# A change to a kernel

A Trainium2 kernel in raw Bass. Each change is traced through the code before it is run; then its result is given, and at the end why.

## The inputs

From the reference program:

~~~python
D_MODEL = 1024
BATCH = 1
SEQ = 512
DEPTH = 2
CHUNK = 64
Q_BLOCK = 128
N_A_LAYERS = DEPTH // 2
N_B_LAYERS = DEPTH - N_A_LAYERS
A_HEADS = 8
A_HEAD_DIM = D_MODEL // (2 * A_HEADS)
B_HEADS = 16
B_HEAD_DIM = D_MODEL // B_HEADS
LEFT_CHUNKS = 8
BAND_CHUNKS = LEFT_CHUNKS + 1
MAX_REL_DIST = 256
D_FF = -(-8 * D_MODEL // (3 * 256)) * 256
ROPE_THETA = 10000.0
LN_EPS = 1e-5
SUBLN_EPS = 1e-5
DEEPNORM_ALPHA = (2 * DEPTH) ** 0.25
DEEPNORM_BETA = (8 * DEPTH) ** -0.25
N_META = 16
EPS = 1e-6
HG_HEADS = 4
HG_DIM = 128
HG_WIDTH = HG_HEADS * HG_DIM
RET_HEADS = 4
RET_DK = 32
RET_DV = 64
RET_QK_WIDTH = RET_HEADS * RET_DK
RET_V_WIDTH = RET_HEADS * RET_DV
ROPE_BASE = 10000.0
LRU_WIDTH = 256
LRU_BLOCKS = 4
LRU_BLOCK = LRU_WIDTH // LRU_BLOCKS
LRU_CONV = 4
LRU_C = 8.0
D_MIX = HG_WIDTH + RET_V_WIDTH + LRU_WIDTH
IN_COLS = sum(IN_SIZES)
IN_SPLITS = tuple(int(s) for s in np.cumsum(IN_SIZES)[:-1])
D_FF_2 = 2816
FFN_CONV = 3
_drawn_inputs = setup_inputs
def setup_inputs(seed=0):
    out = dict(first_inputs(seed))
    for name, value in second_inputs(seed + 1).items():
        if name != "x":
            out[name + "_2"] = value
    return out
def setup_inputs(seed=0):
    import zlib
    import numpy as np
    out = dict(_drawn_inputs(seed))
    spreads = {}
    factors = {'a_subln_g': 4.776,
     'b_rel_bias': 4.545,
     'hg_lb_logits_2': 8.0,
     'hg_norm_g_2': 4.875,
     'ret_norm_g_2': 6.869,
     'lru_gate_a_b_2': 64.0,
     'lru_gate_i_b_2': 33.25,
     'norm_ffn_g_2': 2.955,
     'ffn_conv_b_2': 5.587,
     'final_norm_g_2': 8.014,
     'lru_conv_b_2': 5.985}
    for name, (base, spread) in spreads.items():
        noise = np.random.default_rng([zlib.crc32(name.encode()), seed]).standard_normal(out[name].shape)
        drawn = base * np.exp(spread * noise) if base else spread * noise
        out[name] = __import__('jax').numpy.asarray(drawn.astype(out[name].dtype))
    for name, factor in factors.items():
        out[name] = (out[name] * factor).astype(out[name].dtype)
    return out
~~~

## The kernel

This version passes the check below. Parts that the changes do not touch are left out, as marked.

~~~python
import math
from contextlib import ExitStack
import numpy as np
import concourse.bass as bass
from concourse import mybir
D = 1024
T = 528
META = 16
FF = 2816
NF = FF // 128
ALPHA = 4.0 ** 0.25
RAW = 2
NS = 3
# ... lines 14 to 26 left out
    u, at = 3, 0
    for i, (name, slots) in enumerate(MIXER_TILES):
# ... lines 29 to 31 left out
def unit_plan():
    plan, first = [], {}
    def cols(name, c, nk=8, k0=0):
        plan.append((name, k0, nk, c, 128))
    def wide(name, c):
        plan.append((name, 0, 4, c, 256))
        plan.append((name, 4, 4, c, 256))
    def ffn(stage, win, wout):
        first[stage] = len(plan)
        for m in range(NF):
            cols(win, 128 * m)
            cols(win, FF + 128 * m)
        first[stage + "d"] = len(plan)
        for m in range(8):
            for k0, nk in ((0, 8), (8, 8), (16, 6)):
                cols(wout, 128 * m, nk, k0)
    first["a"] = len(plan)
    for g in range(4):
        for part in (0, 1):
# ... lines 51 to 59 stand in the diff
        for j in range(2):
            cols("b_q", 256 * g + 128 * j)
# ... lines 62 to 70 stand in the diff
        first[f"m{l}"] = len(plan)
        for c in (512, 0, 1536):
            cols(w, c)
        for name, _ in MIXER_TILES:
            c = mixer_column(name)
            if name in WIDE:
                wide(w, c)
            else:
                cols(w, c)
        first[f"mo{l}"] = len(plan)
        for m in range(8):
            cols(f"m_out{l}", 128 * m)
        ffn(f"g{l}", f"g_in{l}", f"g_out{l}")
    return plan, first
def param_columns():
    at, n = {}, 0
# ... lines 87 to 89 left out
        at[name] = n
# ... lines 91 to 106 left out
    def wait_ge(self, sem, value):
        if self.passed.get(id(sem), 0) < value:
            self.engine.wait_ge(sem, value)
            self.passed[id(sem)] = value
    def up(self, *event):
        self.n += 1
        if self.counts.counted:
            assert self.counts.value[event] == (self.sem, self.n), event
        else:
            assert event not in self.counts.value, event
            self.counts.value[event] = (self.sem, self.n)
        return self.sem, 1
# ... lines 119 to 123 left out
class Weave:
    def __init__(self, slots, *works):
        self.works = [[w, n / slots, 0.0] for w, n in works]
    def slot(self):
        for w in self.works:
            w[2] += w[1]
            while w[2] >= 0.999:
                w[2] -= 1.0
                next(w[0], None)
    def finish(self):
        left = [w[0] for w in self.works]
        while left:
            left = [w for w in left if next(w, self) is not self]
class Threads:
    def __init__(self, *works):
        self.works = [[w, n, s0, s1, 0] for w, n, s0, s1 in works]
        self.at = 0
    def slot(self):
        self.at += 1
        for w in self.works:
            due = (self.at - w[2]) * w[1] // (w[3] - w[2])
            while w[4] < min(due, w[1]):
                w[4] += 1
                next(w[0], None)
    def slots(self, n):
        for _ in range(n):
            self.slot()
    def finish(self):
        for w in self.works:
            for _ in w[0]:
                pass
def mixer_threads(hgrn, lru, ret_scores, ret_values, lru_gate, ret_gate):
    return Threads((lru(), 10, 30, 94), (hgrn(0), 16, 1, 57), (hgrn(1), 16, 54, 102), (hgrn(2), 16, 98, 146), (hgrn(3), 16, 145, 193),
                   (ret_scores(), 6, 112, 142), (ret_values(), 8, 157, 185), (ret_gate(), 3, 182, 197), (lru_gate(), 3, 188, 206))
def one(b):
    return [(512 * b, META, T)]
def two(p):
    a = 1024 * p + 248
    return [(a, 0, 264), (a + 264, 264, T)]
# ... lines 163 to 169 stand in the diff
    return [(a, b) for a, b in ((c0, min(c1, 264)), (max(c0, 264), c1)) if a < b]
HV = [(META, 264), (264, T)]
def tokens(s):
    first = (META - 2 if s == 6 else META) if s >= 6 else 0
    return [(first, 264), (264, T)]
def pair_of(p, s):
    return [(1024 * p + 248 + a, a, b) for a, b in tokens(s)]
HALF_BANK = {(6, 0): 3, (7, 0): 4, (6, 1): 5, (7, 1): 6}
# ... lines 178 to 181 left out
def in_bank(b, c0, c1):
    return 512 * b + c0 - META, c0, c1
NAT = [(META + 128 * i, META + 128 * i + 128) for i in range(4)]
NAT5 = [(0, META)] + NAT
def build(nc, wts, xT, mT, pp, cst, cstm, tA, tR, causal, biasT, gates, out, spill):
    F = mybir.dt.float32
    R = mybir.dt.float32r
# ... lines 189 to 192 left out
    plan, first = unit_plan()
# ... lines 194 to 196 left out
    with ctx:
# ... lines 198 to 201 left out
        X = sb("X", [128, 8, T])
        XH = sb("XH", [128, 8, T], R)
        XL = sb("XL", [128, 8, T], R)
# ... lines 205 to 209 left out
        rstd = sb("rstd", [128, T])
# ... lines 211 to 217 left out
        AH = [sb(f"AH{i}", [128, 4, 512], R, ph) for i in range(2)]
        AL = [sb(f"AL{i}", [128, 4, 512], R, ph) for i in range(2)]
        VN = sb("VN", [128, 4, 512], F, ph)
        OH = sb("OH", [128, 8, 512], R, ph)
        OL = sb("OL", [128, 8, 512], R, ph)
        cosA = sb("cosA", [128, 2, 512], F, ph)
# ... lines 224 to 229 stand in the diff
        VB = sb("VB", [128, 4, 512], F, ph)
# ... lines 231 to 236 stand in the diff
        SQ = sb("SQ", [128, 6, T], F, ph)
        ph.close()
        GHH = sb("GHH", [128, NF, T], R, ph)
        GHL = sb("GHL", [128, NF, T], R, ph)
        ph.close()
        GH = sb("GH", [128, 8, T], R, ph)
# ... lines 243 to 252 left out
        S = sb("S", [128, 4, 128], F, ph)
# ... lines 254 to 270 left out
        pe_done, act_done, dve_done, pool_done = (semaphore(n + "_done") for n in ("pe", "act", "dve", "pool"))
# ... lines 272 to 280 left out
        at = Counts()
# ... lines 282 to 291 left out
        C1 = slice(META, T)
# ... lines 293 to 296 left out
        def bank(b, n=512):
            return P[:, 512 * b:512 * b + n]
# ... lines 299 to 318 left out
        def sp_program(nc, e):
# ... lines 320 to 322 left out
            for c in range(NU // 2):
# ... lines 324 to 327 left out
                while swaps and swaps[0][0] + NS <= 2 * (c - RAW) + 1:
                    _, g, n = swaps.pop(0)
# ... lines 330 to 398 left out
        def pe_program(nc, e):
            pe.begin(e)
            free = {b: [] for b in range(8)}
            def take(*banks):
                for b in banks:
                    for event in free[b]:
                        pe.wait_ge(*at(*event))
            def give(banks, *events):
                for b in banks:
                    free[b] = events
            def part(u, k, segs, xh, xl, kx, c0, start, stop, loose=False):
                s = u % NS
                for i, (wb, xb) in enumerate(((WL, xh), (WH, xl), (WH, xh))):
                    for a, x0, x1 in segs:
                        ins = nc.tensor.matmul(P[:, a:a + x1 - x0], wb[:, s, 128 * k:128 * k + 128],
                                               xb[:, kx, x0 - c0:x1 - c0], start=start and i == 0, stop=stop and i == 2,
                                               skip_group_check=loose)
                return ins
# ... lines 417 to 469 left out
            def tile(u, region, xh, xl, slot=None, c0=0):
                pe.wait_ge(*at("wlo", u))
                for k in range(8):
                    ins = part(u, k, region, xh, xl, k, c0, k == 0, k == 7)
                    if k < 7 and slot:
                        slot(k)
                ins.then_inc(*pe.up("unit", u))
                if slot:
                    slot(7)
# ... lines 479 to 498 left out
            def values_of(layer, g, u, slot):
                pe.wait_ge(*at("wlo", u))
                pe.wait_ge(*at("wlo", u + 1))
                for b in range(2):
                    take(b)
                    for k in range(8):
                        for n in range(2):
                            c0, c1 = NAT[2 * b + n]
# ... lines 507 to 511 left out
                        if b == 1 and k == 3:
                            ins.then_inc(*pe.up("unit", u))
                        elif k == 7:
                            ins.then_inc(*pe.up(*(("unit", u + 1) if b else ("vhalf", layer, g))))
# ... lines 516 to 522 left out
            def pair_a(p):
# ... lines 524 to 552 left out
                for lane in range(2):
# ... lines 554 to 561 left out
                    ins.then_inc(*pe.up("apv", p, lane))
                    give((b0 + 1,), ("anorm", p, lane))
                    yield
                for lane in range(2):
# ... lines 566 to 568 left out
                    nc.tensor.matmul(bank(b0), ones_head, tmp[lane][:, 0:512], start=True, stop=True).then_inc(*pe.up("ams", p, lane))
                    give((b0,), ("aln", p, lane))
                    yield
            def layer_a():
                U = first["a"]
                for g in range(4):
                    work = Weave(48, (pair_a(g - 1), 26)) if g else Weave(48)
                    def slot(k):
                        work.slot()
                    if g == 0:
                        early(U, [one(0), one(1), one(2)])
                        for n in range(3):
                            give((n,), ("qraw", 0, n))
                        pe.wait_ge(c_loaded, 16)
                        pe.wait_ge(*at("mask3"))
                    for n in range(3 if g == 0 else 0, 4):
                        b = bank_a(g, n)
                        take(b)
                        tile(U + 6 * g + n, one(b), XH, XL, slot)
# ... lines 588 to 610 stand in the diff
                    take(b)
                    pe.wait_ge(*at("msum", s, 7 - last))
                    ones_sum(ones_mean, rstd, [seg], True, False)
                    for m in range(8 - last, 8):
                        pe.wait_ge(*at("res", s, m, hf))
                        ins = ones_sum(ones_mean, X[:, m, :], [seg], False, m == 7)
# ... lines 617 to 657 left out
                def between(phase, k):
                    if s == 3:
                        if phase == 0 and k in (1, 2):
                            var(1, 2 * k + 2, 2 * k + 3)
                        elif phase == 1 and k % 4 == 3:
                            sums(1, *range(k - 3, k + 1))
                    elif phase == 0:
                        if k == 2:
                            mean(1)
                        elif k >= 4:
                            var(1, 2 * k - 8, 2 * k - 7)
                return between
            def finish_tile(u, region, xh, xl, ks, xev, c0):
                for i, k in enumerate(ks):
                    pe.wait_ge(*at(*xev, k))
# ... lines 673 to 685 stand in the diff
                    u = U + 3 * m + i
                    pe.wait_ge(*at("wlo", u))
                    for k in range(nk):
                        if m == 0:
                            pe.wait_ge(*at(ev, l, kt))
                        ins = part(u, k, r, hh, hl, kt, c0, kt == 0, kt == NF - 1)
                        kt += 1
                    ins.then_inc(*pe.up("unit", u))
            def feed_forward(l, between):
                U = first[f"f{l}"]
                early_one(U, 1 + 2 * l, between)
                for n in range(2 * NF):
                    b = n % 4
                    if n >= 3:
                        take(b)
                        tile(U + n, one(b), XH, XL)
# ... lines 702 to 705 left out
            def group_b(g):
# ... lines 707 to 726 left out
                def values(lane):
# ... lines 728 to 736 left out
                    ins.then_inc(*pe.up("bpv", g, lane))
# ... lines 738 to 749 left out
            def layer_b(between):
# ... lines 751 to 754 left out
                work = Threads()
                def slot(k):
                    work.slot()
                for g in range(4):
# ... lines 759 to 764 left out
                    work = Threads((group_b(g), 33, 3, attention_steps(g)))
                    values_of(1, g, U + 6 * g + 4, slot)
                return work
            def residual(s, tiles, us, xh, xl):
                last = len(us)
# ... lines 770 to 797 left out
            def hgrn(l, h):
# ... lines 799 to 856 left out
                for j in range(4):
                    c0 = META + 128 * j
# ... lines 859 to 923 left out
            def ret_values(l):
# ... lines 925 to 936 left out
                for n in range(2):
# ... lines 938 to 945 left out
                    for j in range(4):
                        c0 = META + 128 * j
# ... lines 948 to 977 left out
            def mixer(l, between):
# ... lines 979 to 985 left out
                def slot(k):
                    works.slot()
# ... lines 988 to 997 left out
                def tiles(m, r):
                    if m < 2:
                        finish_tile(UO + m, r, GH, GL, (6, 7), ("gl", l), 0)
                    else:
                        tile(UO + m, r, GH, GL)
                free[0] = free[1] = free[2] = free[3] = []
                return residual(ver, tiles, ((UO + 6,), (UO + 7,)), GH, GL)
            def conv_glu(l, between):
                U = first[f"g{l}"]
                early_two(U, 5 + 2 * l, between)
                for n in range(2 * NF):
                    p = n % 4
                    if n >= 3:
                        take(2 * p, 2 * p + 1)
                        tile(U + n, pair_of(p, 4 + 2 * l), XH, XL)
                    give((2 * p, 2 * p + 1), ("conv", l, n))
                UD = first[f"g{l}d"]
# ... lines 1015 to 1021 stand in the diff
            rest = feed_forward(1, rest)
            for l in range(2):
                rest = mixer(l, rest)
                rest = conv_glu(l, rest)
        def act_program(nc, e):
            act.begin(e)
            done = [0]
            def high_half(a):
                nc.scalar.activation(WH[:, 0, a:a + 512], raw[:, 0, a:a + 512], ACT.Copy).then_inc(*act.up(*(("whi", 0) if a else ("whi0",))))
            def highs(upto):
                while done[0] <= min(upto, NU - 1):
                    u = done[0]
                    done[0] += 1
                    a = length(u - 1) if u % 2 else 0
                    act.wait_ge(raw_loaded[u // 2 % RAW], 16 * (u // 2 // RAW + 1))
                    if u >= NS:
                        act.wait_ge(*at("unit", u - NS))
                    nc.scalar.activation(WH[:, u % NS, 0:length(u)], raw[:, u // 2 % RAW, a:a + length(u)], ACT.Copy
                                         ).then_inc(*act.up("whi", u))
            def pair_a(p):
                for n in range(10):
                    i, lane = n // 2, n % 2
                    b0, ke = 2 + 2 * lane, 128 * (n // 2 + 1)
                    if n < 8:
                        s = stats(lane, i)
                        act.wait_ge(*at("amax", p, n))
                        if n >= 4:
                            act.wait_ge(*at("at", p, n - 4))
                        elif p:
                            act.wait_ge(*at("at", p - 1, n + 4))
                        nc.scalar.activation(pr(lane, i, 0)[:, 0:ke], bank(b0, ke), ACT.Exp, bias=s[:, 0:1], accum_out=s[:, 2:3]
                                             ).then_inc(*act.up("aexp0", p, n))
                        nc.scalar.activation(pr(lane, i, 1)[:, 0:ke], bank(b0 + 1, ke), ACT.Exp, bias=s[:, 1:2], accum_out=s[:, 3:4]
                                             ).then_inc(*act.up("aexp", p, n))
                    yield
                    if n >= 2:
                        i = (n - 2) // 2
                        act.wait_ge(*at("at", p, n - 2))
                        if p:
                            act.wait_ge(*at("apv", p - 1, lane))
                        nc.scalar.activation(turned(aTs[lane], i),
                                             bank(6, 128 * i + 128).rearrange("p (j c) -> p j c", c=128), ACT.Copy
                                             ).then_inc(*act.up("aT", p, n - 2))
                    yield
                for lane in range(2):
                    act.wait_ge(*at("apv", p, lane))
                    if p:
                        act.wait_ge(*at("ol", 2 * p - 2 + lane))
                    nc.scalar.activation(tmp[lane][:, 0:512], bank(3 + 2 * lane), ACT.Square).then_inc(*act.up("osq", p, lane))
                    yield
                for lane in range(2):
                    act.wait_ge(*at("ams", p, lane))
                    nc.scalar.activation(tmp[lane][:, 0:512], bank(2 + 2 * lane), ACT.Ln, bias=eps5).then_inc(*act.up("aln", p, lane))
                    act.wait_ge(*at("aln", p, lane))
                    nc.scalar.activation(tmp[lane][:, 0:512], tmp[lane][:, 0:512], ACT.Exp, scale=-0.5).then_inc(*act.up("ars", p, lane))
                    yield
                for lane in range(2):
                    act.wait_ge(*at("anorm", p, lane))
                    nc.scalar.activation(OH[:, 2 * p + lane, :], tmp[lane][:, 0:512], ACT.Copy).then_inc(*act.up("oh", 2 * p + lane))
                    yield
            def layer_a():
# ... lines 1083 to 1093 left out
                for g in range(4):
                    work = Weave(48, (pair_a(g - 1), 26)) if g else Weave(48)
# ... lines 1096 to 1120 left out
            def layer_norm(s, ver, units, last):
# ... lines 1122 to 1192 left out
            def root_again(s, hf):
# ... lines 1194 to 1197 left out
                nc.scalar.activation(rstd[:, a:b], rstd[:, a:b], ACT.Exp, scale=-0.5).then_inc(*act.up("rstd", s, hf))
            def feed(s, m, hf):
                a, b = tokens(s)[hf]
                act.wait_ge(*at("rnm", s, m, hf))
                nc.scalar.activation(XH[:, m, a:b], tmp[m % 4][:, a:b], ACT.Copy).then_inc(*act.up("xh", s + 1, m, hf))
            def feed_forward(l):
                U = first[f"f{l}"]
                for n in range(2 * NF):
# ... lines 1206 to 1210 left out
                    act.wait_ge(*at("unit", U + n))
                    if n % 2 == 0:
                        if m >= 4:
                            act.wait_ge(*at("hl", l, m - 4))
                        nc.scalar.activation(tmp[m % 4][:, 0:512], bank(n % 4), ACT.Silu).then_inc(*act.up("silu", l, m))
# ... lines 1216 to 1227 left out
            def group_b(g):
                for n in range(10):
# ... lines 1230 to 1238 left out
                    for hf in range(2):
                        if n >= 2:
                            i, lane = (n - 2) // 2, n % 2
                            act.wait_ge(*at("bt", g, n - 2, hf))
                            if g:
                                act.wait_ge(*at("bpv", g - 1, lane))
# ... lines 1245 to 1248 left out
                for lane in range(2):
                    act.wait_ge(*at("bpv", g, lane))
                    nc.scalar.activation(OH2[:, 2 * g + lane, :], bank(3 + 2 * lane), ACT.Copy).then_inc(*act.up("oh2", 2 * g + lane))
                    yield
            def layer_b():
                U = first["b"]
                nc.scalar.preload_act_table_set("natural_log_exp_and_others")
                work = Threads()
                for g in range(4):
                    for n in range(4):
                        if g or n == 3:
                            work.slots(8)
                        if g == 0 and n == 0:
                            highs(U + NS)
                        act.wait_ge(*at("unit", U + 6 * g + n))
                        if g >= 2:
                            act.wait_ge(*at("bs", g - 2, 7))
                        nc.scalar.activation(BH[g % 2][:, n, :], bank(bank_a(g, n)), ACT.Copy, scale=0.125 if n < 2 else 1.0
                                             ).then_inc(*act.up("bh", g, n))
                        highs(U + 6 * g + n + NS)
                    work.finish()
                    work = Threads((group_b(g), 33, 3, attention_steps(g)))
                    if g >= 2:
                        act.wait_ge(*at("bpv", g - 2, 1))
                    vc = 256 * (g % 2)
                    for b in range(2):
                        work.slots(8)
                        act.wait_ge(*(at("unit", U + 6 * g + 5) if b else at("vhalf", 1, g)))
# ... lines 1277 to 1289 stand in the diff
                for m, us in enumerate(units[:8 - last]):
                    for u in us:
                        highs(u + NS)
                    act.wait_ge(*at("res", s, m))
                    if m == 0:
                        nc.scalar.activation(rstd[:, a0:], X[:, 0, a0:], ACT.Square).then_inc(*act.up("xsq", s, 0))
                    else:
                        if m >= 5:
                            act.wait_ge(*at("ssum", s, m - 4))
                        nc.scalar.activation(tmp[m % 4][:, a0:], X[:, m, a0:], ACT.Square).then_inc(*act.up("xsq", s, m))
                top = units[7 - last][-1] + NS
                def square(m, hf):
                    a, b = tokens(s)[hf]
                    act.wait_ge(*at("res", s, m, hf))
                    act.wait_ge(*at("ssum", s, m - 4))
                    nc.scalar.activation(tmp[m % 4][:, a:b], X[:, m, a:b], ACT.Square).then_inc(*act.up("xsq", s, m, hf))
# ... lines 1306 to 1326 left out
            def hgrn(l, h):
# ... lines 1328 to 1338 left out
                pb = bank(4).rearrange("p (j c) -> p j c", c=128)
# ... lines 1340 to 1428 left out
            def mixer(l):
# ... lines 1430 to 1457 left out
                def rg(u, p, n):
                    act.wait_ge(*at("unit", u))
                    act.wait_ge(*at("la5", l, 1))
                    nc.scalar.activation(rgate[n], pair_bank(p), ACT.Silu).then_inc(*act.up("rg", l, n))
                def ly(u, p, n):
                    act.wait_ge(*at("unit", u))
                    act.wait_ge(*at("hp", l, 3, -1))
                    nc.scalar.activation(tmp[n], pair_bank(p), ACT.Gelu_apprx_tanh).then_inc(*act.up("ly", l, n))
                def wide(name, u, p, slots):
                    dst, c = {"v0": (VI, 0), "v1": (VI, 256), "rv": (VR, 0)}[name]
                    for j, (b, n) in enumerate(((2 * p, 1), (2 * (1 - p), 0), (2 * p + 1, 3))):
                        works.slots(4 if j == 1 else 8)
                        act.wait_ge(*(at("unit", u + 1) if j == 2 else at(name, l, "part", j)))
# ... lines 1471 to 1495 left out
            def conv_glu(l):
                U = first[f"g{l}"]
                a0, a1 = tokens(4 + 2 * l)[0][0], tokens(5 + 2 * l)[0][0]
                for n in range(2 * NF):
# ... lines 1500 to 1505 left out
                    act.wait_ge(*at("unit", U + n))
# ... lines 1507 to 1519 left out
            for k in (0, 2, 4, 6):
                nc.scalar.dma_start(X[:, k, C1], xT[:, k, :]).then_inc(x_loaded[k], 16)
# ... lines 1522 to 1526 left out
            for k in range(8):
                act.wait_ge(x_loaded[k], 16)
                nc.scalar.activation(XH[:, k, C1], X[:, k, C1], ACT.Copy).then_inc(*act.up("xh", 0, k))
                if k == 2:
                    high_half(512)
            highs(2)
# ... lines 1533 to 1543 stand in the diff
                conv_glu(l)
        def v_psum(n):
            b = n // 2
            return P[:, 512 * b + 256 * (n % 2):512 * b + 256 * (n % 2) + 256]
        def dve_program(nc, e):
            dve.begin(e)
            done = [0]
            def lows(upto):
                while done[0] <= min(upto, NU - 1):
                    u = done[0]
                    done[0] += 1
                    a = length(u - 1) if u % 2 else 0
                    dve.wait_ge(*at("whi", u))
                    nc.vector.tensor_tensor(WL[:, u % NS, 0:length(u)], raw[:, u // 2 % RAW, a:a + length(u)],
                                            WH[:, u % NS, 0:length(u)].bitcast(F), ALU.subtract).then_inc(*dve.up("wlo", u))
            def lam():
# ... lines 1560 to 1570 left out
                nc.vector.tensor_scalar(small[:, 2:3], small[:, 2:3], -LAM_INIT, None, ALU.add).then_inc(*dve.up("lam5"))
            def pair_a(p):
                def largest(n):
                    i, lane = n // 2, n % 2
                    b0, ke = 2 + 2 * lane, 128 * (n // 2 + 1)
                    both = P[:, 512 * b0:512 * b0 + 1024].rearrange("p (m c) -> p m c", m=2)[:, :, 0:ke]
                    dve.wait_ge(*at("as", p, n))
                    nc.vector.tensor_reduce(stats(lane, i)[:, 0:2], both, AX.X, ALU.max, negate=True).then_inc(*dve.up("amax", p, n))
                def difference(n):
                    i, lane = n // 2, n % 2
                    ke, s = 128 * (n // 2 + 1), stats(n % 2, n // 2)
                    q = pr(lane, i, 0)[:, 0:ke]
                    dve.wait_ge(*at("aexp", p, n))
                    nc.vector.reciprocal(s[:, 4:6], s[:, 2:4]).then_inc(*dve.up("ar", p, n))
                    dve.wait_ge(*at("ar", p, n))
                    nc.vector.tensor_tensor(s[:, 3:4], s[:, 5:6], small[:, 2:3], ALU.mult).then_inc(*dve.up("ar1", p, n))
                    nc.vector.tensor_scalar(q, q, s[:, 4:5], None, ALU.mult).then_inc(*dve.up("asc", p, n))
                    dve.wait_ge(*at("asc", p, n))
                    nc.vector.scalar_tensor_tensor(q, pr(lane, i, 1)[:, 0:ke], s[:, 3:4], q, ALU.mult, ALU.add).then_inc(*dve.up("adiff", p, n))
                for n in range(10):
                    if n < 8:
                        largest(n)
                    yield
                    if 1 <= n < 9:
                        difference(n - 1)
                    yield
                yield
                yield
                for lane in range(2):
                    dve.wait_ge(*at("ars", p, lane))
                    nc.vector.scalar_tensor_tensor(tmp[lane][:, 0:512], bank(3 + 2 * lane), small[:, 3:4], tmp[lane][:, 0:512],
                                                   ALU.mult, ALU.mult).then_inc(*dve.up("anorm", p, lane))
                    yield
                for lane in range(2):
                    h = 2 * p + lane
                    dve.wait_ge(*at("oh", h))
                    nc.vector.tensor_tensor(OL[:, h, :], tmp[lane][:, 0:512], OH[:, h, :].bitcast(F), ALU.subtract
                                            ).then_inc(*dve.up("ol", h))
                    yield
            def layer_a():
                U = first["a"]
                def rotate(g, n):
# ... lines 1613 to 1618 left out
                    nc.vector.tensor_tensor(q, q, r, ALU.add).then_inc(*dve.up("rope", g, n))
# ... lines 1620 to 1624 left out
                for g in range(4):
                    work = Weave(48, (pair_a(g - 1), 26)) if g else Weave(48)
                    for k in range(0 if g else 24, 48):
                        work.slot()
                        if k % 8 == 2 and k < 40:
                            lows(U + 6 * g + k // 8 - 1 + NS)
                        for n, at_k in enumerate(rope_slots(g)):
                            if k == at_k:
                                rotate(g, n)
                            elif k == at_k + 3:
                                low_part(g, n)
# ... lines 1636 to 1660 stand in the diff
                    a, b = HV[hf]
                    x, pb = X[:, m, a:b], bank(HALF_BANK[m, hf])[:, a - META:b - META]
                    dve.wait_ge(*(at("unit", tiles[m][-1]) if hf else at("uh", s, m)))
                    if s in (0, 2):
                        nc.vector.scalar_tensor_tensor(x, XH[:, m, a:b].bitcast(F), float(ALPHA), pb, ALU.mult, ALU.add
                                                       ).then_inc(*dve.up("reshi", s, m, hf))
                        dve.wait_ge(*at("reshi", s, m, hf))
                        nc.vector.scalar_tensor_tensor(x, XL[:, m, a:b].bitcast(F), float(ALPHA), x, ALU.mult, ALU.add
                                                       ).then_inc(*dve.up("res", s, m, hf))
                    else:
                        dve.wait_ge(*at("xs", s // 2, m))
                        nc.vector.scalar_tensor_tensor(x, x, float(ALPHA), pb, ALU.mult, ALU.add).then_inc(*dve.up("res", s, m, hf))
                def centre(hf, *ms):
                    a, b = HV[hf]
                    pb = bank(mean_bank(s, hf))[:, a - META:b - META]
                    for m in ms:
                        dve.wait_ge(*at("mean", s, hf))
                        nc.vector.tensor_tensor(X[:, m, a:b], X[:, m, a:b], pb, ALU.subtract).then_inc(*dve.up("cen", s, m, hf))
                def normal(m, hf):
                    a, b = HV[hf]
                    dve.wait_ge(*at("rsl", s, hf))
                    if m >= 4:
                        dve.wait_ge(*(at("xf", s, m - 4, hf) if s == 3 else at("xl", ver, m - 4, hf)))
                    if s == 3:
                        nc.vector.tensor_tensor(tmp[m % 4][:, a:b], X[:, m, a:b], rstd[:, a:b], ALU.mult).then_inc(*dve.up("nrm", s, m, hf))
# ... lines 1686 to 1688 left out
                def split(m, hf):
                    a, b = HV[hf]
                    dve.wait_ge(*at("xh", ver, m, hf))
                    nc.vector.scalar_tensor_tensor(XL[:, m, a:b], tmp[m % 4][:, a:b], par("ln_b", p0 + m), XH[:, m, a:b].bitcast(F),
                                                   ALU.add, ALU.subtract).then_inc(*dve.up("xl", ver, m, hf))
# ... lines 1694 to 1775 left out
            def decays(l):
# ... lines 1777 to 1808 left out
                nc.vector.tensor_scalar(d, c, 1.0 / 17, 1.0 / 15, ALU.mult, ALU.add).then_inc(*dve.up("dk", l, 7))
                for i, n in enumerate((13, 11, 9, 7, 5, 3, 1)):
# ... lines 1811 to 1813 left out
                    nc.vector.tensor_scalar(d, d, 1.0 / n, None, ALU.add).then_inc(*dve.up("dk", l, 9 + 2 * i))
# ... lines 1815 to 1817 left out
                nc.vector.scalar_tensor_tensor(d, d, 2.0, a, ALU.mult, ALU.add).then_inc(*dve.up("dk", l, 23))
# ... lines 1819 to 1821 left out
            def group_b(g):
                def biased(n):
# ... lines 1824 to 1835 left out
                    nc.vector.tensor_tensor(both, P[:, 512 * b0:512 * b0 + 1024].rearrange("p (h c) -> p h c", h=2)[:, :, 0:ke],
                                            TM[:, 2 * lane:2 * lane + 2, 512 - ke:512], ALU.add).then_inc(*dve.up("badd", g, n))
                    dve.wait_ge(*at("badd", g, n))
                    nc.vector.tensor_reduce(s[:, 0:2], both, AX.X, ALU.max, negate=True).then_inc(*dve.up("bmax", g, n))
# ... lines 1840 to 1864 left out
            def layer_b():
                U = first["b"]
                def low_part(g, n):
                    dve.wait_ge(*at("bh", g, n))
                    nc.vector.scalar_tensor_tensor(BL[g % 2][:, n, :], bank(bank_a(g, n)), 0.125 if n < 2 else 1.0,
                                                   BH[g % 2][:, n, :].bitcast(F), ALU.mult, ALU.subtract
                                                   ).then_inc(*dve.up("bl", g, n))
                lows(U + NS)
                for n in range(3):
                    low_part(0, n)
                lows(U + 2 + NS)
                for g in range(4):
                    work = Threads((group_b(g), 33, 3, attention_steps(g)))
                    for k in range(attention_steps(g)):
                        work.slot()
                        if k == 1:
                            low_part(g, 3)
                        elif k == 4:
# ... lines 1883 to 1899 stand in the diff
                    for u in us[:-1]:
                        lows(u + NS)
                    dve.wait_ge(*at("unit", us[-1]))
                    if s % 2 == 0:
                        dve.wait_ge(x_back[m], 16 * (s // 2 - 1))
                    nc.vector.tensor_tensor(X[:, m, a0:], X[:, m, a0:], pair_bank(m % 3)[:, a0:], ALU.add).then_inc(*dve.up("res", s, m))
                    if m:
                        dve.wait_ge(*at("xsq", s, m))
                        nc.vector.tensor_tensor(rstd[:, a0:], rstd[:, a0:], tmp[m % 4][:, a0:], ALU.add).then_inc(*dve.up("ssum", s, m))
                    lows(us[-1] + NS)
                top = tiles[7 - last][-1] + NS
                def res(m, hf):
                    a, b = tokens(s)[hf]
                    dve.wait_ge(*(at("unit", tiles[m][-1]) if hf else at("uh", s, m)))
# ... lines 1914 to 1916 left out
                    nc.vector.tensor_tensor(X[:, m, a:b], X[:, m, a:b], P[:, o:o + b - a], ALU.add).then_inc(*dve.up("res", s, m, hf))
# ... lines 1918 to 1929 left out
            def hgrn(l, h):
                lbv = lbvs[l]
                Q, K, A, B = Qs[h % 2], hK, hA, hB
                def prep(lev):
                    b, sz, c0 = lev % 2, 1 << lev, 0 if lev < 4 else META
# ... lines 1935 to 2160 left out
            def conv_glu(l):
                U = first[f"g{l}"]
                a0, a1 = tokens(4 + 2 * l)[0][0], tokens(5 + 2 * l)[0][0]
                for n in range(2 * NF):
# ... lines 2165 to 2173 left out
                    nc.vector.scalar_tensor_tensor(y[:, a0 + 1:T], p[:, a0:T - 1], w(1), y[:, a0 + 1:T], ALU.mult, ALU.add).then_inc(*dve.up("conv1", l, n))
                    dve.wait_ge(*at("conv1", l, n))
                    nc.vector.scalar_tensor_tensor(y[:, a0 + 2:T], p[:, a0:T - 2], w(0), y[:, a0 + 2:T], ALU.mult, ALU.add).then_inc(*dve.up("conv", l, n))
# ... lines 2177 to 2187 left out
            def low_half(a):
                dve.wait_ge(*(at("whi", 0) if a else at("whi0")))
                nc.vector.tensor_tensor(WL[:, 0, a:a + 512], raw[:, 0, a:a + 512], WH[:, 0, a:a + 512].bitcast(F), ALU.subtract
                                        ).then_inc(*dve.up(*(("wlo", 0) if a else ("wlo0",))))
            low_half(0)
            done[0] = 1
            for k in range(8):
                dve.wait_ge(x_loaded[k], 16)
                dve.wait_ge(*at("xh", 0, k))
                nc.vector.tensor_tensor(XL[:, k, C1], X[:, k, C1], XH[:, k, C1].bitcast(F), ALU.subtract).then_inc(*dve.up("xl", 0, k))
                if k == 2:
                    low_half(512)
# ... lines 2200 to 2210 stand in the diff
                conv_glu(l)
        programs = (pe_program, act_program, dve_program, pool_program, sp_program)
        blank = Blank()
        for program in programs:
            program(blank, blank)
        at.counted = True
        block = ctx.enter_context(nc.Block())
        @block.sync
        def _(e):
            sp_program(nc, e)
        @block.gpsimd
        def _(e):
            pool_program(nc, e)
        @block.scalar
        def _(e):
            act_program(nc, e)
        @block.vector
        def _(e):
            dve_program(nc, e)
        @block.tensor
        def _(e):
# ... lines 2232 to 2267 left out
def pack_weights(w):
    plan, _ = unit_plan()
# ... lines 2270 to 2272 left out
        for name, k0, nk, c0, n in plan[2 * c:2 * c + 2]:
# ... lines 2274 to 2277 left out
def pack_params(p):
    at, n = param_columns()
# ... lines 2280 to 2282 left out
    def tiles(a):
        return a.reshape(-1, 128).T
# ... lines 2285 to 2337 left out
~~~

## The check

Each version is built for the chip and then run in the instruction-level simulator with its race detector on. The run must end, and the outputs must be finite and agree with the reference within bounds. A version can fail by a data race, a semaphore race, a deadlock, NaN or inf, wrong values, a read of memory that it has not written, or a refusal by the build. The simulator fills memory that was never written with NaN and refuses most reads of bytes that still belong to an earlier tile.

## Change 1, to the kernel above

~~~diff
--- before.py
+++ after.py
@@ -51,9 +51,17 @@
             for j in range(2):
                 cols("a_qkv", 1024 * part + 256 * g + 128 * j)
         wide("a_qkv", 2048 + 256 * g)
-    first["ao"] = len(plan)
-    for m in range(8):
-        cols("a_o", 128 * m)
+    def output(stage, w):
+        first[stage] = len(plan)
+        for m in (0, 1):
+            cols(w, 128 * m, 6)
+        for m in (2, 3, 4):
+            cols(w, 128 * m)
+        for m in (0, 1):
+            cols(w, 128 * m, 2, 6)
+        for m in (5, 6, 7):
+            cols(w, 128 * m)
+    output("ao", "a_o")
     ffn("f0", "f_in0", "f_out0")
     first["b"] = len(plan)
     for g in range(4):
@@ -62,9 +70,7 @@
         for j in range(2):
             cols("kv", 256 * g + 128 * j)
         wide("kv", 1024 + 256 * g)
-    first["bo"] = len(plan)
-    for m in range(8):
-        cols("b_o", 128 * m)
+    output("bo", "b_o")
     ffn("f1", "f_in1", "f_out1")
     for l in range(2):
         w = f"m_in{l}"
@@ -163,7 +169,11 @@
 def rope_slots(g):
     return (15, 23, 31, 39) if g else (30, 32, 34, 39)
 def attention_steps(g):
-    return 34 if g == 3 else 48
+    return 46 if g == 3 else 48
+def tile_order(s):
+    return (2, 3, 4, 0, 1, 5, 6, 7) if s in (0, 2) else range(8)
+def whole_bank(s, i):
+    return i + 2 if s in (0, 2) and i in (3, 4) else ln_bank(s, i)
 def ln_bank(s, m):
     return (0, 1, 2 if s else 7)[m % 3]
 def segments(c0, c1):
@@ -224,6 +234,7 @@
         qraw = [sb(f"qraw{i}", [128, 512], F, ph) for i in range(2)]
         qswap = [sb(f"qswap{i}", [128, 512], F, ph) for i in range(2)]
         aTs = [sb(f"aT{i}", [128, 1664], F, ph) for i in range(2)]
+        OA = [VN[:, 2 * n:2 * n + 2, 0:256] for n in range(2)]
         ph.close()
         BH = [sb(f"BH{i}", [128, 4, 512], R, ph) for i in range(2)]
         BL = [sb(f"BL{i}", [128, 4, 512], R, ph) for i in range(2)]
@@ -231,6 +242,7 @@
         OH2 = sb("OH2", [128, 8, 512], R, ph)
         OL2 = sb("OL2", [128, 8, 512], R, ph)
         aTB = [[sb(f"aTB{i}{j}", [128, 1664], F, ph) for j in range(2)] for i in range(2)]
+        OB = [VB[:, 2 * n:2 * n + 2, 0:256] for n in range(2)]
         ph.close()
         HH = sb("HH", [128, NF, 512], R, ph)
         HL = sb("HL", [128, NF, 512], R, ph)
@@ -588,23 +600,28 @@
                         give((b,), ("qraw", g, n))
                     values_of(0, g, U + 6 * g + 4, slot)
                     work.finish()
-            def out_first(u, work, xh, xl, ks, regions, xev, c0):
+            def out_first(u, work, xh, xl, ks, regions, xev, c0, s=None, alone=0):
                 for n, r in enumerate(regions):
                     pe.wait_ge(*at("wlo", u + n))
-                    take(*{a // 512 for a, _, _ in r})
+                    banks = {a // 512 for a, _, _ in r}
+                    take(*banks)
                     for i, k in enumerate(ks):
                         pe.wait_ge(*at(*xev, k))
-                        part(u + n, k, r, xh, xl, k, c0, i == 0, False)
+                        whole = n < alone and i == len(ks) - 1
+                        ins = part(u + n, k, r, xh, xl, k, c0, i == 0, whole)
+                        if whole:
+                            ins.then_inc(*pe.up("unit", u + n))
+                            give(banks, ("part", s, n))
                         work.slot()
                 work.finish()
             def layer_norm(s, tiles, us, xh, xl, c0):
                 last = len(us)
-                for m in range(8 - last):
-                    b = ln_bank(s, m)
-                    if m >= 3:
+                for i in range(8 - last):
+                    b = whole_bank(s, i)
+                    if i >= 3:
                         take(b)
-                    tiles(m, one(b))
-                    give((b,), ("res", s, m))
+                    tiles(i, one(b))
+                    give((b,), ("res", s, tile_order(s)[i]))
                 def mean(hf):
                     b = mean_bank(s, hf)
                     seg = in_bank(b, *HV[hf])
@@ -673,13 +690,18 @@
                     ins = part(u, k, region, xh, xl, k, c0, False, i == len(ks) - 1)
                 ins.then_inc(*pe.up("unit", u))
             def out_and_norm(s, u, work, oh, ol, ev):
-                out_first(u, work, oh, ol, range(6), [one(ln_bank(s, m)) for m in range(3)], (ev,), META)
-                def tiles(m, r):
-                    if m < 3:
-                        finish_tile(u + m, r, oh, ol, (6, 7), (ev,), META)
+                out_first(u, work, oh, ol, range(6), [one(0), one(1)] + [one(ln_bank(s, i)) for i in range(3)], (ev,), META, s, 2)
+                def tiles(i, r):
+                    if i < 3:
+                        finish_tile(u + 2 + i, r, oh, ol, (6, 7), (ev,), META)
+                    elif i < 5:
+                        pe.wait_ge(*at("wlo", u + 2 + i))
+                        for k in range(2):
+                            ins = part(u + 2 + i, k, r, oh, ol, 6 + k, META, k == 0, k == 1)
+                        ins.then_inc(*pe.up("unit", u + 2 + i))
                     else:
-                        tile(u + m, r, oh, ol, c0=META)
-                return layer_norm(s, tiles, ((u + 6,), (u + 7,)), oh, ol, META)
+                        tile(u + 2 + i, r, oh, ol, c0=META)
+                return layer_norm(s, tiles, ((u + 8,), (u + 9,)), oh, ol, META)
             def down(U, m, r, hh, hl, ev, l, c0):
                 kt = 0
                 for i, nk in enumerate((8, 8, 6)):
@@ -1015,7 +1037,7 @@
                 return residual(5 + 2 * l, lambda m, r: down(UD, m, r, GHH, GHL, "ghl", l, 0), (range(UD + 21, UD + 24),), GHH, GHL)
             warm_up()
             layer_a()
-            rest = out_and_norm(0, first["ao"], Weave(18, (pair_a(3), 26)), OH, OL, "ol")
+            rest = out_and_norm(0, first["ao"], Weave(30, (pair_a(3), 26)), OH, OL, "ol")
             rest = feed_forward(0, rest)
             work = layer_b(rest)
             rest = out_and_norm(2, first["bo"], work, OH2, OL2, "ol2")
@@ -1277,13 +1299,13 @@
                         for n in (2 * b, 2 * b + 1):
                             nc.scalar.activation(VB[:, n, vc:vc + 256], v_psum(n), ACT.Copy).then_inc(*act.up("v", 1, g, n))
                     highs(U + 6 * g + 5 + NS)
-                work.slots(18)
+                output_tail(first["bo"], work)
+            def output_tail(U, work):
+                for k in range(30):
+                    work.slot()
+                    if k in (6, 12):
+                        highs(U + k // 6 - 1 + NS)
                 work.finish()
-            def tail(slots, work):
-                w = Weave(slots, work)
-                for _ in range(slots):
-                    w.slot()
-                w.finish()
             def residual(s, units, last):
                 a0 = tokens(s)[0][0]
                 nc.scalar.preload_act_table_set("natural_log_exp_and_others")
@@ -1533,11 +1555,11 @@
             act.wait_ge(c_loaded, 16)
             act.wait_ge(p_loaded, 16)
             layer_a()
-            tail(18, (pair_a(3), 26))
-            layer_norm(0, 1, range(first["ao"], first["ao"] + 6), 2)
+            output_tail(first["ao"], Weave(30, (pair_a(3), 26)))
+            layer_norm(0, 1, range(first["ao"] + 2, first["ao"] + 8), 2)
             feed_forward(0)
             layer_b()
-            layer_norm(2, 3, range(first["bo"], first["bo"] + 6), 2)
+            layer_norm(2, 3, range(first["bo"] + 2, first["bo"] + 8), 2)
             feed_forward(1)
             for l in range(2):
                 mixer(l)
@@ -1636,25 +1658,34 @@
                     work.finish()
                 lows(U + 23 + NS)
             def layer_norm(s, ver, tiles, last):
-                for m, us in enumerate(tiles[:8 - last]):
+                order = tile_order(s)
+                for i, us in enumerate(tiles[:8 - last]):
+                    m, pb = order[i], bank(whole_bank(s, i))
                     for u in us[:-1]:
                         lows(u + NS)
                     dve.wait_ge(*at("unit", us[-1]))
-                    if s in (0, 2):
-                        nc.vector.scalar_tensor_tensor(X[:, m, C1], XH[:, m, C1].bitcast(F), float(ALPHA), bank(ln_bank(s, m)),
-                                                       ALU.mult, ALU.add).then_inc(*dve.up("reshi", s, m))
+                    if s in (0, 2) and i == 2:
+                        lows(us[-1] + NS)
+                    if s in (0, 2) and m < 2:
+                        dve.wait_ge(*at("partlo", s, m))
+                        halves = "p (a c) -> p a c"
+                        nc.vector.tensor_tensor(X[:, m, C1].rearrange(halves, c=256), (OB if s else OA)[m], pb.rearrange(halves, c=256),
+                                                ALU.add).then_inc(*dve.up("res", s, m))
+                    elif s in (0, 2):
+                        nc.vector.scalar_tensor_tensor(X[:, m, C1], XH[:, m, C1].bitcast(F), float(ALPHA), pb, ALU.mult, ALU.add
+                                                       ).then_inc(*dve.up("reshi", s, m))
                         dve.wait_ge(*at("reshi", s, m))
                         nc.vector.scalar_tensor_tensor(X[:, m, C1], XL[:, m, C1].bitcast(F), float(ALPHA), X[:, m, C1],
                                                        ALU.mult, ALU.add).then_inc(*dve.up("res", s, m))
                     else:
                         dve.wait_ge(*at("xs", s // 2, m))
-                        nc.vector.scalar_tensor_tensor(X[:, m, C1], X[:, m, C1], float(ALPHA), bank(ln_bank(s, m)),
-                                                       ALU.mult, ALU.add).then_inc(*dve.up("res", s, m))
-                    if m:
-                        dve.wait_ge(*at("res", s, m))
-                        nc.vector.tensor_tensor(rstd[:, C1], X[:, 0, C1] if m == 1 else rstd[:, C1], X[:, m, C1], ALU.add
-                                                ).then_inc(*dve.up("msum", s, m))
+                        nc.vector.scalar_tensor_tensor(X[:, m, C1], X[:, m, C1], float(ALPHA), pb, ALU.mult, ALU.add
+                                                       ).then_inc(*dve.up("res", s, m))
                     lows(us[-1] + NS)
+                    for n in (range(1, 5) if i == 4 else (i,) if i > 4 else ()) if s in (0, 2) else (i,) if i else ():
+                        dve.wait_ge(*at("res", s, order[n]))
+                        nc.vector.tensor_tensor(rstd[:, C1], X[:, order[0], C1] if n == 1 else rstd[:, C1], X[:, order[n], C1], ALU.add
+                                                ).then_inc(*dve.up("msum", s, n))
                 top = tiles[7 - last][-1] + NS
                 p0 = 16 * (s // 2) + 8 * (s % 2)
                 def res(m, hf):
@@ -1883,17 +1914,33 @@
                             lows(U + 6 * g + 3 + NS)
                         elif g == 3 and k == 18:
                             lows(U + 23 + NS)
+                        elif g == 3 and k in (23, 29):
+                            partial(2, first["bo"], (k - 16) // 6 - 1)
+                        elif g == 3 and k in (24, 30):
+                            lows(first["bo"] + (k - 16) // 6 - 1 + NS)
                         elif g < 3 and k > 16:
                             if k % 8 == 1 and k > 17:
                                 low_part(g + 1, k // 8 - 3)
                             elif k % 8 == 2:
                                 lows(U + 6 * g + 3 + k // 8 + NS)
                     work.finish()
-            def tail(slots, work):
-                w = Weave(slots, work)
-                for _ in range(slots):
-                    w.slot()
-                w.finish()
+            def partial(s, U, n):
+                parts, halves = OB if s else OA, "p (a c) -> p a c"
+                dve.wait_ge(*at("unit", U + n))
+                dve.wait_ge(*at("bpv" if s else "apv", 2, 1))
+                nc.vector.scalar_tensor_tensor(parts[n], XH[:, n, C1].bitcast(F).rearrange(halves, c=256), float(ALPHA),
+                                               bank(n).rearrange(halves, c=256), ALU.mult, ALU.add).then_inc(*dve.up("part", s, n))
+                dve.wait_ge(*at("part", s, n))
+                nc.vector.scalar_tensor_tensor(parts[n], XL[:, n, C1].bitcast(F).rearrange(halves, c=256), float(ALPHA), parts[n],
+                                               ALU.mult, ALU.add).then_inc(*dve.up("partlo", s, n))
+            def output_tail(U, work):
+                for k in range(30):
+                    work.slot()
+                    if k in (7, 13):
+                        partial(0, U, k // 6 - 1)
+                    elif k in (8, 14):
+                        lows(U + k // 6 - 1 + NS)
+                work.finish()
             def residual(s, tiles, last, g0):
                 a0 = tokens(s)[0][0]
                 for m, us in enumerate(tiles[:8 - last]):
@@ -2200,11 +2247,11 @@
             lows(2)
             lam()
             layer_a()
-            tail(18, (pair_a(3), 26))
-            layer_norm(0, 1, [(first["ao"] + m,) for m in range(8)], 2)
+            output_tail(first["ao"], Weave(30, (pair_a(3), 26)))
+            layer_norm(0, 1, [(first["ao"] + 2 + i,) for i in range(8)], 2)
             feed_forward(0)
             layer_b()
-            layer_norm(2, 3, [(first["bo"] + m,) for m in range(8)], 2)
+            layer_norm(2, 3, [(first["bo"] + 2 + i,) for i in range(8)], 2)
             feed_forward(1)
             for l in range(2):
                 mixer(l)
~~~

### Trace

1. The diff, hunk by hunk.
 - `unit_plan`: `a_o` and `b_o` go from 8 to 10 units each, ordered 0(6 k), 1(6 k), 2, 3, 4, 0(2 k), 1(2 k), 5, 6, 7.
 - `attention_steps(3)` goes from 34 to 46. `tile_order` and `whole_bank` are new; the latter puts i=3 and i=4 in banks 5 and 6.
 - `OA`/`OB` are views of `VN`/`VB`, columns 0:256.
 - PE: `out_first` closes two partial tiles in banks 0 and 1. `layer_norm` and `out_and_norm` use the new order and units; the weave is 30 slots.
 - ACT: `output_tail` adds highs at k=6 and 12. The unit ranges become +2 to +7.
 - DVE `layer_norm`: `pb`, a `partlo` branch, and the `msum` sums moved and grouped. `partial`, the layer_b calls and `output_tail` are added; the unit lists begin at +2.

2. Weight stream. `first["ao"]` is 4*6=24, so ten units keep the later parities and NU even. Pair lengths in k are (6,6), (8,8), (8,2), (2,8), (8,8). `a = length(u - 1)` handles short units, and `f_out` already has 6-k ones. Do five regions overrun NS=3 slots? Unit 27 uses the slot of unit 24, and `highs` waits for unit 24, which the `whole` branch now increments. Unit 28 likewise waits for 25. Units 26, 27 and 28 then stay resident until `finish_tile`. The slots suffice.

3. Does the tail deadlock in A? PE increments unit 24 after 5 slots and unit 25 after 11.
 - ACT at k=6 waits for unit 24 and makes whi 27; at k=12 it waits for unit 25 and makes whi 28.
 - DVE does partial 0 at k=7, wlo 27 at k=8, partial 1 at k=13, wlo 28 at k=14.
 - PE needs part 0 at 12 slots, wlo 27 and part 1 at 18, wlo 28 at 24.
 - By k=13 DVE has taken 12 of 26 steps, the last two `largest(5)` and `difference(4)`, so `as 5` is needed. PE blocks on nothing from partial 1 at DVE k=13 before its slot 18. The PE score lines are left out, but the printed waits close no cycle.

4. In B, DVE at k=23 gives (23-16)//6-1=0, at k=29 it gives 1, and the lows at 24 and 30 are +3 and +4. `lows(U + 23 + NS)` at k=18 has already supplied bo+2. ACT's 16 value slots plus 30 make 46. The pattern matches A.

5. Who owns the bytes of `OA` and `OB`? Group g uses columns `256 * (g % 2)`; the printed `vc` shows this for VB. Group 3 holds 256:512, and group 2 held 0:256. `partial` waits `("bpv" if s else "apv", 2, 1)`, the last reader of group 2. For n=0,1 the views are [128,2,256] over rows 0:2 and 2:4, disjoint. The VN writes are left out.

6. Banks. Regions are 0, 1, 0, 1, then 7 (s=0) or 2 (s=2). The second use of bank 0 takes `("part", s, 0)`, after DVE has read it. Bank 2 in B is entered at slot 40: (40-3)*33//43=28 steps, against (28-3)*33//31=26 before, so later in the attention work. Bank 5 carries `anorm` for lane 1 in A, and `take(5)` waits for that. Later half-tile takes are in lines left out.

7. Operands. Each `partial` op has one PSUM input, and the late add has one PSUM input beside an SBUF view. 512 columns split as 2 by 256, so the shapes match. `partlo` is waited on before `OA` is read. `reshi` and `part` are each waited on before the next in-place operation.

8. DVE order and units: i=0 reads unit +2 for tile 2, i=3 reads +5 for tile 0 from bank 5, i=5 reads +7 for tile 5. i=0 supplies wlo +5, i=1 supplies +6, and i=2 supplies +7 early. `tiles[6]` and `tiles[7]` are +8 and +9, matching PE's `us`. `top` is +10, the first feed-forward unit.

9. Now the sums. The old loop body had `res` m, then `dve.wait_ge(*at("res", s, m))`, then `msum` m. Since `res` m came after `msum` m-1 in the same counter, that wait also covered the previous write of `rstd`. The new loop does nothing for i=1..3 and at i=4 runs `range(1, 5)`:
 - n=1: wait `res` of tile 3, rstd = X[2] + X[3], inc msum 1.
 - n=2: wait `res` of tile 4, rstd = rstd + X[4].
 - n=3: wait `res` of tile 0, then rstd + X[0].
 - n=4: wait `res` of tile 1, then rstd + X[1].

10. Does any of these waits cover msum n-1? All four `res` increments were issued before msum 1, so their counts are smaller than msum 1's. With res of tile 1 at count R, msum 1 is above R, yet n=2, 3 and 4 wait for at most R. Several of the waits are not even emitted, because `passed` already has a higher value. `lows(us[-1] + NS)` stands before msum 1, and nothing stands between the sums. `rstd[:, C1]` is therefore written by msum 1 and read and rewritten by msum 2 with no semaphore between them, and again for 3 and 4.

11. Does the Vector queue alone order them? The Trainium skill's page "VectorE: DVE Perf Modes" says the drain between two Vector operations does not make a same-engine read-after-write safe, and reports stale tails when no semaphore stands between. This kernel waits on its own increments elsewhere: `reshi` before the XL add, `asc` before `adiff`, `conv1` before `conv`. The unordered accesses remain.

12. The i=5 sum is covered: its `res` wait lies after msum 4. The defect is confined to the group at i=4, executed for s=0 and again for s=2. The s=1 and s=3 path keeps one sum per tile with its own later `res` wait.

13. Weighing: streaming, bank reuse and the `OA`/`OB` views hold as far as printed. The back-to-back updates of `rstd` are unordered on every schedule, first at s=0, before any output. The race detector should report that read-after-write.

Verdict before the run: it fails with a data race (chance of passing: 7 in 100).

### Result

The version failed with a data race.

~~~text
RaceCondition: Single-core race (core 0)
READ(rstd) without proper synchronization with prior op WRITE(rstd) which is DVE instruction #302, but this READ is only synchronized with DVE instructions through #297.
Prior Instruction I-4337 : DVE TensorTensor out=[dt.float32@rstd_set+16:[[528, 128], [1, 512]]] in=[dt.float32@X_set+1072:[[4224, 128], [1, 512]], dt.float32@X_set+1600:[[4224, 128], [1, 512]]] op=AluOpType.add  update:S[dve_done]++1
Current Instruction I-4339 : DVE TensorTensor wait:S[dve_done]>=297 out=[dt.float32@rstd_set+16:[[528, 128], [1, 512]]] in=[dt.float32@rstd_set+16:[[528, 128], [1, 512]], dt.float32@X_set+2128:[[4224, 128], [1, 512]]] op=AluOpType.add  update:S[dve_done]++1
~~~

## Trying a fix

Step 10 found this. At s=0, instruction 302 is `msum` 1 (X offsets 1072 and 1600, tiles 2 and 3); I-4339 is `msum` 2, adding tile 4 (offset 2128) behind only that tile's `res`, 297. Each later sum needs the preceding `msum`.

~~~diff
--- before.py
+++ after.py
@@ -1685,4 +1685,6 @@
                     for n in (range(1, 5) if i == 4 else (i,) if i > 4 else ()) if s in (0, 2) else (i,) if i else ():
                         dve.wait_ge(*at("res", s, order[n]))
+                        if n > 1:
+                            dve.wait_ge(*at("msum", s, n - 1))
                         nc.vector.tensor_tensor(rstd[:, C1], X[:, order[0], C1] if n == 1 else rstd[:, C1], X[:, order[n], C1], ALU.add
                                                 ).then_inc(*dve.up("msum", s, n))
~~~

Sums 2, 3 and 4 each wait for the completed previous write of `rstd`, at s=0 and s=2. The event precedes its waiter on the same engine, so no cycle or count change arises. For s=1, s=3 and n=5 the later `res` count already covers it. The remaining risk is a hidden fault in the new bank order, the `VN` and `VB` views or left-out half-tile lines; the printed waits there look sound. Chance of passing: 87 in 100.

The patched version passed the check.

The run confirms the missing waits as the cause, in the simulator only, as the patched version was not run on a chip. The patch cures the fault. It keeps the partial tiles, the bank order and the grouped sums, and gives up only the freedom of sums 2 to 4 to start before the previous one ends. For n=5 and for s=1 and s=3 its wait adds nothing. No other printed place needs mending.

## Why change 1 failed

The rule that decides the case is the race detector's: a read needs a wait that covers the write before it, or an explicit drain between them, even when both run on the Vector engine. The Trainium skill's page "VectorE: DVE Perf Modes" agrees that the drain after every Vector operation is no fence. Its measured stale cases are a `[P,1]` operand and a just-written tail, so harm from equal 512-column adds on a chip is not settled.

The trace in hindsight. Steps 9 and 10 decided it, in their finding that all four `res` counts precede msum 1.

Step 10 is false in "Several of the waits are not even emitted". Before the group, the highest `dve_done` count waited for was `reshi` of tile 4, one below `res` of tile 4. So only the wait of n=1 is dropped; those of n=2, 3 and 4 are emitted and are merely too low.

Step 7 is false in "Each `partial` op has one PSUM input". Only the first op of `partial` reads `bank(n)`; the second reads `XL` and `parts[n]`, both in SBUF. This breaks no rule and does not change the verdict.

The patched version adds only the msum waits, so its pass settles, for the check, the doubts on streaming, deadlock, bank reuse and `OA`/`OB`. Steps 3, 5 and 6 rested partly on left-out lines (PE scores, VN writes, half-tile takes).

To carry over. When accumulation steps on the Vector engine are regrouped and issued back to back, check that before each step some wait reaches the previous accumulator write's own increment, or that an explicit drain stands between them. A wait that covered it before may have done so only because its producer was issued after that write.
